# A change to a kernel

A Trainium2 kernel in raw Bass. Each change is traced through the code before it is run; then its result is given, and at the end why.

## The inputs

From the reference program:

~~~python
D_MODEL = 1024
BATCH = 1
SEQ = 256
DEPTH = 2
DEC_BATCH = 8
DEC_SEQ = 1
PAST_LEN = 256
PAGE_SIZE = 128
N_META = 16
N_EVEN = (DEPTH + 1) // 2
N_ODD = DEPTH // 2
D_SSM = D_MODEL // 2
SSM_GROUP = 16
N_SSM_GROUPS = D_SSM // SSM_GROUP
SSM_STATE = 64
N_HEADS = 8
HEAD_DIM = 64
D_ATT = N_HEADS * HEAD_DIM
N_IDX_HEADS = 8
IDX_DIM = 64
TOPK_MAX = 256
QBLOCK = 64
ROPE_THETA = 10000.0
POOL_WINDOWS = (2, 4, 8, 16)
POOL_GROUP_DIM = D_MODEL // len(POOL_WINDOWS)
POOL_HIST = max(POOL_WINDOWS) - 1
D_FF = 2816
N_EXPERTS = 8
TOP_K_EXPERTS = 2
D_FF_EXPERT = 3584
EPS = 1e-6
SPLITS = (D_SSM, D_SSM + D_ATT, D_SSM + 2 * D_ATT, D_SSM + 3 * D_ATT,
          D_SSM + 3 * D_ATT + N_IDX_HEADS * IDX_DIM,
          D_SSM + 3 * D_ATT + N_IDX_HEADS * IDX_DIM + IDX_DIM)
D_IN0 = SPLITS[-1] + N_IDX_HEADS
kernel_name = "hybrid_s5_dsa_pool_moe_step"
~~~

The reference program's inputs, by name, type and shape:

~~~text
x_prompt: float32 [1, 256, 1024]
x_sample: float32 [8, 1, 1024]
cache_k: float32 [1, 20, 128, 8, 64]
cache_v: float32 [1, 20, 128, 8, 64]
cache_kidx: float32 [1, 20, 128, 64]
page_table: int32 [8, 2]
state_ssm_re: float32 [1, 8, 32, 64]
state_ssm_im: float32 [1, 8, 32, 64]
state_pool: float32 [1, 8, 15, 1024]
meta_tokens: float32 [16, 1024]
norm_mix0: float32 [1, 1024]
w_in0: float32 [1, 1024, 2632]
q_norm: float32 [1, 64]
k_norm: float32 [1, 64]
ssm_lambda_re: float32 [1, 32, 64]
ssm_lambda_im: float32 [1, 32, 64]
ssm_log_dt: float32 [1, 32]
ssm_b_re: float32 [1, 32, 64, 16]
ssm_b_im: float32 [1, 32, 64, 16]
ssm_c_re: float32 [1, 32, 16, 64]
ssm_c_im: float32 [1, 32, 16, 64]
ssm_d: float32 [1, 512]
ssm_w_glu: float32 [1, 512, 512]
w_out0: float32 [1, 1024, 1024]
norm_ffn0: float32 [1, 1024]
ffn_w_gate: float32 [1, 1024, 2816]
ffn_w_up: float32 [1, 1024, 2816]
ffn_w_down: float32 [1, 2816, 1024]
norm_mix1: float32 [1, 1024]
pool_w: float32 [1, 4, 256, 256]
pool_scale: float32 [1, 1024]
norm_ffn1: float32 [1, 1024]
router_w: float32 [1, 1024, 8]
moe_w_gate: float32 [1, 8, 1024, 3584]
moe_w_up: float32 [1, 8, 1024, 3584]
moe_w_down: float32 [1, 8, 3584, 1024]
~~~

## The kernel

This version passes the check below. Parts that the changes do not touch are left out, as marked.

~~~python
import math
from contextlib import ExitStack
import numpy as np
import concourse.bass as bass
from concourse import mybir
F32 = mybir.dt.float32
I32 = mybir.dt.int32
U32 = mybir.dt.uint32
F32R = mybir.dt.float32r
ALU = mybir.AluOpType
ACT = mybir.ActivationFunctionType
AX = mybir.AxisListType
P = 128
D = 1024
C = D // P
NP_ = 272
NB = 8
T = NP_ + NB
TC = 3
TCN = [128, 128, 24]
QN = [128, 128, 16]
KN = [128, 256, 272]
H = 8
# ... lines 24 to 29 left out
FE = 3584
NE = 8
FC = FE // 512
# ... lines 33 to 39 left out
MAGIC = 12582912.0
WINDOWS = (2, 4, 8, 16)
NORM_AT = 1
# ... lines 43 to 49 stand in the diff
              ("c", NJ * 2 * 32)]
def offsets(cols):
    at, out = 0, {}
# ... lines 53 to 58 left out
PARAM_AT, PARAM_N = offsets(PARAM_COLS)
def shape_constants():
    c = np.zeros((P, CONST_N), np.float32)
    def put(name):
        a, n = CONST_AT[name]
        return c[:, a:a + n]
# ... lines 65 to 78 left out
    for tc in range(TC):
        t = tc * P + p
        init = np.where(np.arange(NP_)[None, :] <= t[:, None], 0.0, NEG)
        if tc == 2:
# ... lines 83 to 88 stand in the diff
        put("d8")[:, b * NB + b] = 1.0
        for half in range(2):
# ... lines 91 to 96 stand in the diff
MIXER_UNITS = ["u", "qi", "kw", "q", "k", "v", "glu", "wout0", "wout1"]
DENSE_UNITS = [f"ffn{i}" for i in range(FT // 2)] + [f"down{i}" for i in range(C)] + ["pool"]
UNITS = MIXER_UNITS + DENSE_UNITS
# ... lines 100 to 105 left out
def slot_before(n):
    earlier = [m for m in range(n) if slot_of(m) == slot_of(n)]
# ... lines 108 to 169 left out
def bank_uses(name):
    if name in SAMPLE_FILLS:
        return SAMPLE_FILLS.index(name) + 1
# ... lines 173 to 185 stand in the diff
PASSES_EXTRA = 4
PASSES = NE + PASSES_EXTRA
BLOCK = 1024
# ... lines 189 to 201 left out
PASS_BLOCKS = [(kind, j, q) for kind, j in PASS_UNITS for q in range(4)]
NBLK = len(PASS_BLOCKS)
PASS_BLOCK_AT = {b: n for n, b in enumerate(PASS_BLOCKS)}
# ... lines 205 to 212 stand in the diff
    with ExitStack() as ctx:
        sems = {}
        def sem(name):
            if name not in sems:
                sems[name] = ctx.enter_context(nc.semaphore(name))
            return sems[name]
        def sb(name, n, dt=F32):
            return ctx.enter_context(nc.sbuf_tensor(name, [P, n], dt))
        consts = sb("consts", CONST_KEPT)
        M2 = 14100
        small = sb("small", 1300)
        small_i = sb("small_i", 64, I32)
        expo = sb("expo", NJ, I32)
        with ExitStack() as early:
            low, params, xT, hT, ring = [early.enter_context(nc.sbuf_tensor(name, [P, n], F32)) for name, n in (
                ("low", M2), ("params", PARAM_N), ("xT", C * T), ("hT", C * T), ("ring", RING * SLOT))]
        WX_AT = PARAM_N - C * T
        UT_AT = SLOTS * SLOT + 2 * NJ * NP_ + 10 * NP_ + 2 * T + NB * 2 * HD + NB * 64 + T
        with ExitStack() as outs:
            qsr = outs.enter_context(nc.sbuf_tensor("qsr", [P, 2 * 512 + 32], F32R))
            outs.enter_context(nc.sbuf_tensor("under_wx", [P, M2 + WX_AT - 2 * 512 - 32], F32))
            wxr = outs.enter_context(nc.sbuf_tensor("wxr", [P, C * T], F32R))
            outs.enter_context(nc.sbuf_tensor("under_al", [P, PARAM_N - WX_AT + 4 * T], F32))
            alr = outs.enter_context(nc.sbuf_tensor("alr", [P, 4 * T], F32R))
            outs.enter_context(nc.sbuf_tensor("under_ul", [P, UT_AT], F32))
# ... lines 238 to 247 stand in the diff
        ybr = sb("ybr", 2 * D, F32R)
        sb("under_hT", PARAM_N + 2 * C * T - 2 * C * P - 2 * 2 * 512 - 2 * D)
        raw_w = sb("raw_w", PLACES * 2 * BLOCK)
        split = sb("split", PLACES * 2 * BLOCK, F32R)
        bank = [ctx.enter_context(nc.psum_tensor(f"bank{b}", [P, 512], F32)) for b in range(8)]
        bank_full = [sem(f"bank{b}_full") for b in range(8)]
        bank_free = [sem(f"bank{b}_free") for b in range(8)]
        slot_full = [sem(f"slot{s}_full") for s in range(SLOTS + 1)]
        def const(name):
            at, n = CONST_AT[name]
            return consts[:, at:at + n]
# ... lines 259 to 261 left out
        def carve(tensor, start):
            at = [start]
            def take(n):
                v = tensor[:, at[0]:at[0] + n]
                at[0] += n
                return v
# ... lines 268 to 277 left out
        tk, _ = carve(small, 0)
# ... lines 279 to 290 left out
        cur = tk(6)
        f16 = [tk(NJ) for _ in range(14)]
        tk, at = carve(low, 0)
# ... lines 294 to 325 left out
        tk, at = carve(ring, m1)
# ... lines 327 to 332 left out
        rope_c, rope_s = tabs[:, 0:T], tabs[:, T:2 * T]
        kin = tk(NB * 2 * HD).rearrange("p (b g d) -> p b g d", b=NB, g=2)
        qibd = tk(NB * 64)
# ... lines 336 to 341 left out
        tk, at = carve(ring, m1)
# ... lines 343 to 360 left out
        after = SLOT * RING - PLACES * 2 * BLOCK + FF_PLACES * 2 * BLOCK
# ... lines 362 to 364 left out
        tk, at = carve(low, 2 * FT * T)
# ... lines 366 to 368 left out
        tk, at = carve(low, 0)
# ... lines 370 to 372 left out
        tk, at = carve(low, FT * T + C * T + 6 * T)
# ... lines 374 to 381 left out
        hn4 = hnr[:, :].rearrange("p (r t d) -> p r t d", r=2, t=TC)
        pick = pickr[:, :].rearrange("p (t s) -> p t s", t=TC)
        yb3 = ybr[:, :].rearrange("p (r d) -> p r d", r=2)
        tk, at = carve(late, 0)
        acc = tk(TC * D).rearrange("p (t d) -> p t d", t=TC)
# ... lines 387 to 397 left out
        xrow = tk(D)
        sel, gate, slot_v, rk = [tk(TC * NE).rearrange("p (t e) -> p t e", t=TC) for _ in range(4)]
        pslot = tk((PASSES + 1) * TC).rearrange("p (i t) -> p i t", i=PASSES + 1)
        pgate = tk((PASSES + 1) * TC).rearrange("p (i t) -> p i t", i=PASSES + 1)
        pexp = tk(PASSES)
        cand = tk(TC * 16).rearrange("p (t b e) -> p t b e", t=TC, b=2)
        gcand = tk(TC * 16).rearrange("p (t b e) -> p t b e", t=TC, b=2)
        over, ranko = tk(16), tk(16)
# ... lines 406 to 411 stand in the diff
        g12 = tk(4 * TC).rearrange("p (k t) -> p k t", k=4)
# ... lines 413 to 418 stand in the diff
            eng.wait_ge(bank_free[bank_of(name)], bank_uses(name))
        def pass_filled(eng, name, i):
            b = PASS_BANK[name]
            eng.wait_ge(bank_full[b], FIRST_FILL[b] + len(PASS_FILLS[b]) * i + PASS_FILL_AT[name] + 1)
        def pass_emptied(eng, name, i):
            b = PASS_BANK[name]
            eng.wait_ge(bank_free[b], FIRST_FILL[b] + len(PASS_FILLS[b]) * i + PASS_FILL_AT[name] + 1)
        def past_filled(eng, name, i):
            b = PASS_BANK[name]
            assert PASS_FILL_AT[name] == len(PASS_FILLS[b]) - 1
            eng.wait_ge(bank_full[b], FIRST_FILL[b] + len(PASS_FILLS[b]) * i)
        def past_emptied(eng, name, i):
            b = PASS_BANK[name]
            assert PASS_FILL_AT[name] == len(PASS_FILLS[b]) - 1
            eng.wait_ge(bank_free[b], FIRST_FILL[b] + len(PASS_FILLS[b]) * i)
# ... lines 434 to 456 left out
        def _(sp):
            def to_slot(n, dst, src):
                sp.dma_start(dst, src).then_inc(slot_full[slot_of(n)], 16)
            def load_unit(n):
# ... lines 461 to 466 left out
                cols = {"u": 0, "q": 512, "k": 1024, "v": 1536, "qi": 2048}
# ... lines 468 to 489 left out
            sp.dma_start(pages[0:1, :], a["page_table"]).then_inc(sem("pages_in"), 16)
            sp.wait_ge(sem("x_in"), 16)
# ... lines 492 to 497 stand in the diff
                    for b in range(NB):
                        for g in range(2):
                            page = sp.value_load(pages[0:1, 2 * b + g:2 * b + g + 1], min_val=0, max_val=a["n_pool"] - 1)
# ... lines 501 to 508 left out
            sp.wait_ge(sem("rs_ready"), 2)
            sp.wait_ge(sem("last_state"), 1)
# ... lines 511 to 524 left out
            def expert_half(e, after, h):
                kind, j = PASS_UNITS[h // 2]
                k, s = h % 2, h % PLACES
                if kind == "down":
                    f = 4 * j + 2 * k
                    src = a["moe_down"].rearrange("e (f p) n -> p (e f) n", p=P)[:, bass.ds(e * (FE // P) + f, 2), :]
                else:
                    src = a["moe_" + kind][bass.ds(e, 1), k * 512:(k + 1) * 512, j * 512:(j + 1) * 512].rearrange(
# ... lines 533 to 553 left out
            sp.wait_ge(sem("count_ready"), 1)
# ... lines 555 to 571 left out
        def _(pool):
            done = [0]
            def link(ins):
                done[0] += 1
                ins.then_inc(sem("pool_step"), 1)
                pool.wait_ge(sem("pool_step"), done[0])
# ... lines 578 to 580 left out
            nc.gpsimd.memset(qibd, 0.0).then_inc(sem("zeroed"), 1)
# ... lines 582 to 651 left out
            for t in range(TC):
                pool.dma_start(o["kidx"][t * P:t * P + TCN[t], :], z3["kid"][0:TCN[t], t, :]).then_inc(sem("ki_out"), 16)
            filled(pool, ("y", 3))
            nc.gpsimd.memset(psbd, 0.0).then_inc(sem("probs_zeroed"), 1)
            for n in ("v", "k"):
                for t in range(TC):
                    name = (n if n == "v" else "kt", t)
                    emptied(pool, name)
                    pool.dma_start(o[n][t * P:t * P + TCN[t], :], z3[n][0:TCN[t], t, :]).then_inc(sem("kv_out"), 16)
            filled(pool, ("wout", C - 1))
            pool.dma_start(hist.rearrange("p c b r -> p (c b r)"), a["hist"]).then_inc(sem("hist_in"), 16)
            pool.wait_ge(sem("pooled"), len(WINDOWS))
            filled(pool, ("pool", C - 1))
# ... lines 665 to 670 stand in the diff
            def open_fill(name):
                if bank_uses(name) > 1:
                    pe.wait_ge(bank_free[bank_of(name)], bank_uses(name) - 1)
# ... lines 674 to 1074 left out
            def first_rows(half):
                b = PASS_BANK[("gather", half)]
                pe.wait_ge(bank_free[b], BEFORE_FILL[b])
# ... lines 1078 to 1080 left out
                last.then_inc(bank_full[b], 1)
            def first_turn(half):
                b = PASS_BANK[("gather", half)]
                pe.wait_ge(bank_free[b], BEFORE_FILL[b] + 1)
                for q in range(4):
# ... lines 1086 to 1091 stand in the diff
                    last = mm(bank[b][:, :], pickTr[:, t * P:(t + 1) * P], yb3[:, part, half * 512:(half + 1) * 512],
                              start=(part == 0), stop=(part == 1))
                last.then_inc(bank_full[b], 1)
# ... lines 1095 to 1097 left out
            pe.wait_ge(sem("pick_ready"), 1)
# ... lines 1099 to 1104 left out
            for half in range(2):
                b = PASS_BANK[("y", half)]
                pe.wait_ge(bank_free[b], BEFORE_FILL[b])
# ... lines 1108 to 1116 stand in the diff
                    return bank[b]
                def pfull(name):
                    return bank_full[PASS_BANK[name]]
                def split_mm(outs, n, xs):
# ... lines 1121 to 1123 left out
                    for hi, lo, out, cols, start, stop in xs:
# ... lines 1125 to 1130 left out
                        if stop:
                            last.then_inc(outs, 1) if not isinstance(outs, dict) else last.then_inc(outs[cols.start], 1)
# ... lines 1133 to 1142 left out
                def hidden_T(j):
                    out = open_pass(("hT", j))
                    pass_emptied(pe, ("up", j), i)
# ... lines 1146 to 1165 stand in the diff
                    last.then_inc(pfull(("gather", half)), 1)
                for half in range(2):
                    past_emptied(pe, ("gather", half), i)
                for kind, j in PASS_UNITS:
# ... lines 1170 to 1173 left out
                    for q in range(4):
                        if kind == "down":
                            down_block(j, q)
                        else:
                            split_mm(pfull((kind, j)), PASS_BLOCK_AT[(kind, j, q)],
                                     [(xg4[:, 0, c, :], xg4[:, 1, c, :], out[:, :], slice(512 * (c % 2), 512 * (c % 2) + 512),
# ... lines 1180 to 1210 stand in the diff
            A = nc.scalar.activation
            first = PARAM_AT["h0r"][0]
            act.dma_start(params[:, 0:first], a["params"][:, 0:first]).then_inc(sem("params_in"), 16)
# ... lines 1214 to 1220 left out
            def root(k):
                filled(act, f"norm{k}")
                A(std, ps(f"norm{k}")[:, 0:T], ACT.Sqrt, bias=eps, scale=1.0 / D).then_inc(free(f"norm{k}"), 1)
# ... lines 1224 to 1228 left out
            act.wait_ge(sem("zeroed"), 1)
# ... lines 1230 to 1488 left out
            A(g12[:, 1, :], g12[:, 0, :], ACT.Exp).then_inc(sem("router_exp"), 1)
# ... lines 1490 to 1494 left out
                        copy_out(("xn", t, i), acc[0:n, t, i * 512:(i + 1) * 512], ps(("xn", t, i))[0:n, :])
            token_copies((0, 1))
            for half in range(2):
                b = PASS_BANK[("gather", half)]
                act.wait_ge(bank_full[b], BEFORE_FILL[b] + 1)
                A(xrow[:, half * 512:(half + 1) * 512], bank[b][:, :], ACT.Copy).then_inc(bank_free[b], 1)
            for half in range(2):
                b = PASS_BANK[("gather", half)]
                act.wait_ge(bank_full[b], BEFORE_FILL[b] + 2)
# ... lines 1504 to 1528 stand in the diff
                    if kind == "gate" and q == 3:
                        if j >= 2:
                            pass_emptied(act, ("up", j - 2), i)
                        pass_filled(act, ("gate", j), i)
                        b = PASS_BANK[("gate", j)]
# ... lines 1534 to 1545 stand in the diff
                    if (kind, j, q) == ("down", FC - 2, 2):
                        hidden_high(FC - 1)
                if another:
                    for n in range(AHEAD):
                        high_part(i + 1, n)
            n_last = act.value_load(exp_i[0:1, PASSES + 1:PASSES + 2], min_val=NE - 1, max_val=PASSES - 1)
# ... lines 1552 to 1557 stand in the diff
                  ACT.Copy).then_inc(sem("high_copied"), 1)
        @block.vector
        def _(dve):
            TT, TS, STT = nc.vector.tensor_tensor, nc.vector.tensor_scalar, nc.vector.scalar_tensor_tensor
            done = [0]
            def link(ins):
                done[0] += 1
                ins.then_inc(sem("dve_step"), 1)
                dve.wait_ge(sem("dve_step"), done[0])
            def norm(k, g):
                emptied(dve, f"norm{k}")
                link(nc.vector.reciprocal(rs, std))
                for c in range(C):
                    STT(h3[:, c, :], x3[:, c, :], g[:, c:c + 1], rs, ALU.mult, ALU.mult).then_inc(sem("normed"), 1)
# ... lines 1572 to 1673 left out
            for name in FILLS[FILL_NO[("qi", 0)]:FILL_NO[LOOP_END]]:
# ... lines 1675 to 1677 left out
                elif kind in ("qis", "qs", "ks"):
                    filled(dve, name)
                    TT(zs[:, name[1], :], ps(name)[:, 0:T], rope_s, ALU.mult).then_inc(free(name), 1)
                    if name == ("qis", 3):
                        rotate(qiT3, 0, name).then_inc(sem("qi_ready"), 1)
                        dve.wait_ge(sem("qi_ready"), 1)
                        dve.wait_ge(sem("zeroed"), 1)
                        for hh in range(2):
# ... lines 1686 to 1691 stand in the diff
                        link(rotate(qT3, 1, name))
                        root_inverse("qn", 0)
# ... lines 1694 to 1696 left out
                elif kind == "kis":
                    filled(dve, name)
                    TT(zs[0:HD, 0, :], ps(name)[0:HD, 0:T], rope_s[0:HD, :], ALU.mult).then_inc(free(name), 1)
# ... lines 1700 to 1709 left out
                elif kind in ("qe", "ke"):
                    dst = qT3 if kind == "qe" else kT3
# ... lines 1712 to 1872 left out
                TT(ffa[:, f % 2, :], ps(("gate", f))[:, 0:T], rs, ALU.mult).then_inc(free(("gate", f)), 1)
# ... lines 1874 to 1877 left out
                TT(ffa[:, 2 + f % 2, :], ps(("up", f))[:, 0:T], rs, ALU.mult).then_inc(free(("up", f)), 1)
# ... lines 1879 to 1950 left out
            TT(sel, sel, const("valid")[:, 0:TC].unsqueeze(2).to_broadcast([P, TC, NE]), ALU.mult).then_inc(sem("picked"), 1)
            dve.wait_ge(sem("picked"), 1)
            dve.wait_ge(sem("hn_zeroed"), 1)
            for t in range(TC):
                for i in range(2):
                    n, cols = TCN[t], slice(i * 512, (i + 1) * 512)
                    dve.wait_ge(sem("hn_high"), 2 * t + i + 1)
                    low_rows = hn4[0:n, 1, t, cols] if t < 2 else hn4[LOW_ROWS:LOW_ROWS + n, 0, t, cols]
                    STT(low_rows, ps(("h2n", t, i))[0:n, :], token_rs[0:n, t:t + 1], hn4[0:n, 0, t, cols].bitcast(F32),
                        ALU.mult, ALU.subtract).then_inc(free(("h2n", t, i)), 1)
# ... lines 1961 to 1963 left out
            link(TS(slot_v, slot_v, -1.0, None, ALU.add))
            link(nc.vector.tensor_copy(slot_v[LOW_ROWS:LOW_ROWS + 24, 2, :], slot_v[0:24, 2, :]))
# ... lines 1966 to 1971 stand in the diff
            nc.vector.tensor_tensor_scan(ranko, ones[:, 0:16], over, 0.0, ALU.mult, ALU.add).then_inc(free("rank"), 1)
            emptied(dve, "rank")
            TS(exp_i[:, PASSES:PASSES + 1], ranko[:, 15:16], float(NE), None, ALU.add)
            TS(exp_i[:, PASSES + 1:PASSES + 2], ranko[:, 15:16], float(NE - 1), None, ALU.add).then_inc(sem("count_ready"), 1)
# ... lines 1976 to 1982 left out
            def gathered_low(half):
                cs = slice(4 * half, 4 * half + 4)
                dve.wait_ge(sem("high_copied"), half + 1)
                TT(xg4[:, 1, cs, :], bank[PASS_BANK[("gather", half)]][:, :].rearrange("p (c s) -> p c s", c=4),
                   xg4[:, 0, cs, :].bitcast(F32), ALU.subtract).then_inc(bank_free[PASS_BANK[("gather", half)]], 1)
            for k in range(4):
# ... lines 1989 to 1995 stand in the diff
                for t in range(TC):
                    sv_ = src[:, t, :, :].rearrange("p b e -> p (b e)").unsqueeze(1).to_broadcast([P, 4, 16])
# ... lines 1998 to 2009 stand in the diff
            nc.vector.tensor_copy(exp_i[:, 0:PASSES], pexp).then_inc(sem("passes_ready"), 1)
            dve.wait_ge(sem("passes_ready"), 1)
            def add_scattered(k, b):
                t, half = k // 2, k % 2
                n = TCN[t]
                dst = acc[0:n, t, half * 512:(half + 1) * 512]
# ... lines 2016 to 2048 stand in the diff
                    if kind == "gate" and q == 3 and j > 0:
                        hidden_low(j - 1)
                    if kind == "up" and q == 3:
                        pass_emptied(dve, ("gate", j), i)
                        pass_filled(dve, ("up", j), i)
                        if j >= 2:
# ... lines 2055 to 2087 stand in the diff
    def per_channel(v):
        return v.reshape(-1, P).T
    x = np.concatenate([i["meta_tokens"], i["x_prompt"][0], i["x_sample"][:, 0]], axis=0)
    p = np.zeros((P, PARAM_N), f)
    def put(name, v):
        at, n = PARAM_AT[name]
        p[:, at:at + n] = v.reshape(-1, n)
# ... lines 2095 to 2148 left out
~~~

## The check

Each version is built for the chip and then run in the instruction-level simulator with its race detector on. The run must end, and the outputs must be finite and agree with the reference within bounds. A version can fail by a data race, a semaphore race, a deadlock, NaN or inf, wrong values, a read of memory that it has not written, or a refusal by the build. The simulator fills memory that was never written with NaN and refuses most reads of bytes that still belong to an earlier tile.

## Change 1, to the kernel above

~~~diff
--- before.py
+++ after.py
@@ -43,7 +43,7 @@
 GELU_C = math.sqrt(2.0 / math.pi)
 CONST_COLS = [("ident", 128), ("ones", 128), ("tri", 128), ("iota", 128), ("swap", 128), ("hsel", 14),
               ("init", 816), ("rsel", 64), ("m24", 24), ("d8", 64), ("rw", 64), ("valid", 4),
-              ("ecol", 16), ("hmask", H), ("bsel", NB), ("rope_c", T), ("rope_s", T)]
+              ("ecol", 16), ("tok", 2 * TC + 1), ("hmask", H), ("bsel", NB), ("rope_c", T), ("rope_s", T)]
 PARAM_COLS = [("g_mix0", C), ("g_ffn0", C), ("g_mix1", C), ("g_ffn1", C), ("pool_scale", C),
               ("d_skip", 4), ("lam_re", NJ), ("lam_im", NJ), ("log_dt", NJ), ("qg", HD), ("kg", HD),
               ("router", C * NE), ("h0r", NJ * NB), ("h0i", NJ * NB), ("b", 4 * 2 * 128),
@@ -83,6 +83,8 @@
             init[32:40] = np.where(np.arange(NP_)[None, :] < SK, 0.0, NEG)
         put("init")[:, tc * NP_:(tc + 1) * NP_] = init
         put("valid")[:, tc] = t < T
+        put("tok")[:, tc] = np.where(t < T, t, 0)
+        put("tok")[:, TC + tc] = np.where(t < T, t - 2 * T, 0)
     for b in range(NB):
         put("rsel")[32 + b, b * H:(b + 1) * H] = 1.0
         put("m24")[b * H:(b + 1) * H, 16 + b] = 1.0
@@ -91,6 +93,7 @@
             put("bsel")[HD * half + b * H:HD * half + (b + 1) * H, b] = 1.0
     for g, w in enumerate(WINDOWS):
         put("rw")[:, g * 16:g * 16 + w - 1] = w * (1.0 / np.arange(1, w, dtype=np.float32))
+    put("tok")[:, 2 * TC] = 2 * T + p
     put("hmask")[:] = (p[:, None] % H == np.arange(H)[None, :])
     put("ecol")[:] = np.tile(np.arange(NE), 2)[None, :]
     return c
@@ -173,13 +176,15 @@
     return FILL_NO[name] // BANKS + 1
 PASS_FILLS = [[("gate", j) for j in range(0, FC, 2)], [("up", j) for j in range(0, FC, 2)],
               [("gate", j) for j in range(1, FC, 2)] + [("gather", 1)], [("up", j) for j in range(1, FC, 2)],
-              [("scatter", 1), ("scatter", 3), ("hT", 0), ("scatter", 5)] + [("hT", j) for j in range(1, FC)],
-              [("y", 0)], [("y", 1)],
-              [("scatter", k) for k in (0, 2, 4)] + ["pickT", ("rows", 0), ("rows", 1), ("gather", 0)]]
+              [("hT", j) for j in range(FC)], [("y", 0)], [("y", 1)], ["slots", ("gather", 0)]]
+LAST_FILLS = [len(names) for names in PASS_FILLS]
+LAST_FILLS[2] -= 1
+LAST_FILLS[7] = 1
 PASS_BANK = {name: b for b, names in enumerate(PASS_FILLS) for name in names}
 PASS_FILL_AT = {name: k for names in PASS_FILLS for k, name in enumerate(names)}
 BEFORE_FILL = [sum(bank_of(n) == b for n in FILLS) for b in range(BANKS)] + [len(SAMPLE_FILLS)]
-AHEAD_FILLS = {PASS_BANK[name]: k for name, k in ((("gather", 0), 2), (("gather", 1), 2), (("y", 0), 1), (("y", 1), 1))}
+AHEAD_FILLS = {PASS_BANK[name]: k for name, k in ((("gather", 0), 2), (("gather", 1), 2), (("y", 0), 1), (("y", 1), 1),
+                                                   (("hT", 0), 1))}
 FIRST_FILL = [n + AHEAD_FILLS.get(b, 0) for b, n in enumerate(BEFORE_FILL)]
 GATHER_PARTS = [(0, 0), (0, 1), (1, 0), (1, 1), (2, 0)]
 LOW_ROWS = 32
@@ -205,8 +210,8 @@
 PASS_HALVES = NBLK // 2
 RAW_USES = PASS_HALVES // PLACES
 FIRST_HIGH, FIRST_LOW = 3, 4
-HIGH_ORDER = ([("y", 0), ("y", 1)] + [("hT", j) for j in range(FC - 1)] + [("gather", 0), ("gather", 1)]
-              + [("hT", FC - 1)])
+HIGH_ORDER = [("hT", j) for j in range(FC - 1)] + [("gather", 0), ("gather", 1), ("hT", FC - 1)]
+LAST_HIGHS = [("hT", j) for j in range(FC)]
 LAST_BANKS = (7, 4, 0, 1, 2, 3)
 HIGH_AT = {name: k for k, name in enumerate(HIGH_ORDER)}
 def hybrid_step(nc, a, o):
@@ -238,10 +243,14 @@
             ulr = outs.enter_context(nc.sbuf_tensor("ulr", [P, 4 * T], F32R))
         with ExitStack() as middle:
             hffr = middle.enter_context(nc.sbuf_tensor("hffr", [P, 2 * FT * T], F32R))
+        LATE_N = M2 - 2 * TC * D - 2 * TC * P
+        with ExitStack() as moved:
+            rows_sum = moved.enter_context(nc.sbuf_tensor("rows_sum", [P, 2 * TC * D], F32))
+            moved.enter_context(nc.sbuf_tensor("under_y_row", [P, 2 * TC * P + LATE_N + 2 * C * P + 2 * 2 * 512], F32))
+            y_row = moved.enter_context(nc.sbuf_tensor("y_row", [P, D], F32))
         hnr = sb("hnr", 2 * TC * D, F32R)
         pickr = sb("pickr", TC * P, F32R)
         pickTr = sb("pickTr", TC * P, F32R)
-        LATE_N = M2 - 2 * TC * D - 2 * TC * P
         late = sb("late", LATE_N)
         xgr = sb("xgr", 2 * C * P, F32R)
         hbr = sb("hbr", 2 * 2 * 512, F32R)
@@ -406,6 +415,10 @@
         oh = tk(4 * 16).rearrange("p (k e) -> p k e", k=4)
         prod = tk(TC * 4 * 16).rearrange("p (t k e) -> p t k e", t=TC, k=4)
         idxf = tk(TC * 8).rearrange("p (t e) -> p t e", t=TC)
+        pdst = tk(PASSES * TC).rearrange("p (i t) -> p i t", i=PASSES)
+        dstv = tk(TC * NE).rearrange("p (t e) -> p t e", t=TC)
+        dcand = tk(TC * 16).rearrange("p (t b e) -> p t b e", t=TC, b=2)
+        dcur = tk(2 * TC).rearrange("p (t k) -> p t k", t=TC)
         oh1, oh2 = [tk(TC * NE).rearrange("p (t e) -> p t e", t=TC) for _ in range(2)]
         lgt = tk(TC * NE).rearrange("p (t e) -> p t e", t=TC)
         m8r = tk(TC * 8).rearrange("p (t e) -> p t e", t=TC)
@@ -413,6 +426,10 @@
         assert at[0] <= LATE_N, at
         exp_i, idx_u = small_i[:, 0:PASSES + 2], small_i[:, 16:40].bitcast(U32)
         pages = small_i[:, 48:64]
+        slots_now, slots_kept = small_i[:, 40:42], small_i[:, 42:43]
+        hn_rows = nc.dram_tensor("hn_rows", (T, D), F32).ap()
+        y_rows = nc.dram_tensor("y_rows", (2 * T + P, D), F32).ap()
+        rows4 = rows_sum[:, :].rearrange("p (r t d) -> p r t d", r=2, t=TC)
         def filled(eng, name):
             eng.wait_ge(bank_full[bank_of(name)], bank_uses(name))
         def emptied(eng, name):
@@ -492,6 +509,11 @@
             sp.wait_ge(sem("consts_in"), 16)
             for n in range(len(MIXER_UNITS) - 1):
                 load_unit(n)
+                if n == 3:
+                    sp.wait_ge(sem("zeroed"), 1)
+                    for h in range(2):
+                        sp.dma_start(y_rows[0:5 * P, h * 512:(h + 1) * 512].rearrange("(b p) n -> p b n", p=P),
+                                     qibd.unsqueeze(1).to_broadcast([P, 5, 512])).then_inc(sem("y_rows_zeroed"), 16)
                 if n == 2:
                     sp.dma_start(tabs, a["consts"][:, CONST_KEPT:]).then_inc(sem("tables_in"), 16)
                     sp.wait_ge(sem("pages_in"), 16)
@@ -665,6 +687,55 @@
             nc.gpsimd.memset(hn4[:, :, 2, :].bitcast(F32), 0.0).then_inc(sem("hn_zeroed"), 1)
             emptied(pool, "norm3")
             nc.gpsimd.memset(pickTr[:, :].bitcast(F32), 0.0).then_inc(sem("late_zeros"), 1)
+            for half in range(2):
+                b = PASS_BANK[("gather", half)]
+                pool.wait_ge(bank_full[b], BEFORE_FILL[b] + 1)
+            link(nc.gpsimd.tensor_copy(rows4[0:24, 1, 2, :], rows4[LOW_ROWS:LOW_ROWS + 24, 0, 2, :]))
+            for t in range(TC):
+                last = TT(rows4[0:TCN[t], 0, t, :], rows4[0:TCN[t], 0, t, :], rows4[0:TCN[t], 1, t, :], ALU.add)
+            last.then_inc(sem("rows_summed"), 1)
+            pool.wait_ge(sem("rows_summed"), 1)
+            for t in range(TC):
+                pool.dma_start(hn_rows[t * P:t * P + TCN[t], :], rows4[0:TCN[t], 0, t, :]).then_inc(sem("hn_out"), 16)
+            pool.wait_ge(sem("pages_in"), 16)
+            def wait_count(s, n):
+                pool.wait_ge(s, n)
+                pool.sem_inc(sem("pool_passed"))
+            nc.gpsimd.tensor_copy(slots_kept, const("tok")[:, 2 * TC:2 * TC + 1]).then_inc(sem("slots_moved"), 1)
+            pool.wait_ge(sem("slots_moved"), 1)
+            pool.wait_ge(sem("y_rows_zeroed"), 32)
+            pool.wait_ge(bank_free[PASS_BANK[("hT", 0)]], BEFORE_FILL[PASS_BANK[("hT", 0)]] + 1)
+            pool.wait_ge(sem("hn_out"), 16 * TC)
+            pool.wait_ge(sem("count_ready"), 1)
+            n_pass = pool.value_load(exp_i[0:1, PASSES:PASSES + 1], min_val=NE, max_val=PASSES)
+            n_last = pool.value_load(exp_i[0:1, PASSES + 1:PASSES + 2], min_val=NE - 1, max_val=PASSES - 1)
+            def scatter_rows(i):
+                for half in range(2):
+                    past_emptied(pool, ("y", half), i)
+                pool.sem_inc(sem("pool_passed"))
+                pool.indirect_dma_start(
+                    out=y_rows, out_offset=bass.IndirectOffsetOnAxis(ap=slots_kept.bitcast(U32), axis=0), in_=y_row[:, :],
+                    in_offset=None, bounds_check=2 * T + P - 1).then_inc(sem("y_out"), 16)
+            with pool.Fori(0, n_last) as i:
+                scatter_rows(i)
+                wait_count(sem("y_out"), 16 * i + 16)
+                nc.gpsimd.tensor_copy(slots_kept, slots_now[:, 1:2]).then_inc(sem("slots_moved"), 1)
+                wait_count(sem("slots_moved"), i + 2)
+                pass_emptied(pool, "slots", i)
+                for half in range(2):
+                    past_filled(pool, ("gather", half), i)
+                pool.sem_inc(sem("pool_passed"))
+                pool.indirect_dma_start(
+                    out=xrow, out_offset=None, in_=hn_rows,
+                    in_offset=bass.IndirectOffsetOnAxis(ap=slots_now[:, 0:1].bitcast(U32), axis=0),
+                    bounds_check=T - 1).then_inc(sem("rows_in"), 16)
+                wait_count(sem("rows_in"), 16 * i + 16)
+            scatter_rows(n_last)
+            wait_count(sem("y_out"), 16 * n_pass)
+            for k in range(2):
+                for t in range(TC):
+                    pool.dma_start(rows4[0:TCN[t], k, t, :], y_rows[k * T + t * P:k * T + t * P + TCN[t], :]
+                                   ).then_inc(sem("earlier_rows"), 16)
         @block.tensor
         def _(pe):
             mm = nc.tensor.matmul
@@ -1086,6 +1157,10 @@
                     cols = slice((4 * half + q) * P, (4 * half + q + 1) * P)
                     last = nc.tensor.transpose(bank[b][:, q * P:(q + 1) * P], xrow[:, cols], ident)
                 last.then_inc(bank_full[b], 1)
+            def slot_numbers(out):
+                for t in range(TC):
+                    last = mm(out[:, 0:2], pick[:, t, :].bitcast(F32), dcur[:, t, :], start=(t == 0), stop=(t == TC - 1))
+                return last
             def scatter_half(k, b):
                 t, half = k // 2, k % 2
                 for part in range(2):
@@ -1108,9 +1183,14 @@
                 for k in range(2):
                     last = mm(bank[b][:, k * 256:(k + 1) * 256], pickTr[:, 0:P], pickTr[:, 0:256], start=True, stop=True)
                 last.then_inc(bank_full[b], 1)
+            b = PASS_BANK[("hT", 0)]
+            pe.wait_ge(bank_free[b], BEFORE_FILL[b])
+            pe.wait_ge(sem("places_ready"), 1)
+            slot_numbers(bank[b]).then_inc(bank_full[b], 1)
             pe.wait_ge(sem("count_ready"), 1)
             n_pass = pe.value_load(exp_i[0:1, PASSES:PASSES + 1], min_val=NE, max_val=PASSES)
-            with pe.Fori(0, n_pass) as i:
+            n_last = pe.value_load(exp_i[0:1, PASSES + 1:PASSES + 2], min_val=NE - 1, max_val=PASSES - 1)
+            def one_pass(i, another):
                 def open_pass(name):
                     b = PASS_BANK[name]
                     pe.wait_ge(bank_free[b], FIRST_FILL[b] + len(PASS_FILLS[b]) * i + PASS_FILL_AT[name])
@@ -1146,20 +1226,9 @@
                     for f in range(4):
                         last = nc.tensor.transpose(out[:, f * P:(f + 1) * P], hb[:, j % 2, f * P:(f + 1) * P], ident)
                     last.then_inc(pfull(("hT", j)), 1)
-                def scatter_pair(t):
-                    for half in range(2):
-                        past_emptied(pe, ("y", half), i)
-                        open_pass(("scatter", 2 * t + half))
-                        scatter_half(2 * t + half, PASS_BANK[("scatter", 2 * t + half)])
-                def gather_rows(half):
-                    out = open_pass(("rows", half))
-                    for t, part in GATHER_PARTS:
-                        last = mm(out[:, :], pick[:, t, :], hn4[:, part, t, half * 512:(half + 1) * 512],
-                                  start=(t == 0 and part == 0), stop=(t == TC - 1))
-                    last.then_inc(pfull(("rows", half)), 1)
                 def turn_rows(half):
                     out = open_pass(("gather", half))
-                    pass_emptied(pe, ("rows", half), i)
+                    pe.wait_ge(sem("rows_in"), 16 * i + 16)
                     for q in range(4):
                         cols = slice((4 * half + q) * P, (4 * half + q + 1) * P)
                         last = nc.tensor.transpose(out[:, q * P:(q + 1) * P], xrow[:, cols], ident)
@@ -1180,31 +1249,27 @@
                                        c == 0, c == C - 1) for c in (2 * q, 2 * q + 1)])
                         if (kind, j, q) == ("down", FC - 2, 1):
                             hidden_T(FC - 1)
-                    if kind == "gate" and j == 0:
-                        scatter_pair(0)
-                    elif kind == "gate":
+                    if kind == "gate" and j:
                         hidden_T(j - 1)
-                    elif (kind, j) == ("up", 0):
-                        scatter_pair(1)
-                    elif (kind, j) == ("up", 1):
-                        scatter_pair(2)
-                    elif (kind, j) == ("down", 0):
-                        out = open_pass("pickT")
+                    elif (kind, j) == ("down", 2) and another:
+                        out = open_pass("slots")
+                        pe.wait_ge(sem("pick_ready"), i + 2)
+                        slot_numbers(out).then_inc(pfull("slots"), 1)
+                    elif (kind, j) == ("down", 2):
+                        out = open_pass("slots")
                         for t in range(TC):
                             last = nc.tensor.transpose(out[:, t * P:(t + 1) * P], pick[:, t, :].bitcast(F32), ident)
-                        last.then_inc(pfull("pickT"), 1)
-                    elif (kind, j) == ("up", FC - 1):
+                        last.then_inc(pfull("slots"), 1)
+                    elif (kind, j) == ("up", FC - 1) and another:
                         for half in range(2):
                             turn_rows(half)
-                    if (kind, j) == ("up", FC - 2):
-                        pe.wait_ge(sem("pick_ready"), i + 2)
-                        gather_rows(0)
-                    elif (kind, j) == ("gate", FC - 1):
-                        gather_rows(1)
+            with pe.Fori(0, n_last) as i:
+                one_pass(i, True)
+            one_pass(n_last, False)
             for half in range(2):
                 past_emptied(pe, ("y", half), n_pass)
             for k, b in enumerate(LAST_BANKS):
-                pe.wait_ge(bank_free[b], FIRST_FILL[b] + len(PASS_FILLS[b]) * n_pass)
+                pe.wait_ge(bank_free[b], FIRST_FILL[b] + len(PASS_FILLS[b]) * n_last + LAST_FILLS[b])
                 scatter_half(k, b)
         @block.scalar
         def _(act):
@@ -1504,25 +1569,26 @@
                 A(xg4[:, 0, 4 * half:4 * half + 4, :], bank[b][:, :].rearrange("p (c s) -> p c s", c=4),
                   ACT.Copy).then_inc(sem("high_copied"), 1)
             token_copies((2,))
+            def take_slots(numbers):
+                A(slots_now[:, 0:1], numbers[:, 0:1], ACT.Copy)
+                return A(slots_now[:, 1:2], numbers[:, 1:2], ACT.Identity, bias=const("tok")[:, 2 * TC:2 * TC + 1])
+            b = PASS_BANK[("hT", 0)]
+            act.wait_ge(bank_full[b], BEFORE_FILL[b] + 1)
+            take_slots(bank[b]).then_inc(bank_free[b], 1)
             act.wait_ge(sem("count_ready"), 1)
             n_pass = act.value_load(exp_i[0:1, PASSES:PASSES + 1], min_val=NE, max_val=PASSES)
             def one_pass(i, another):
-                def take(name, dst, src):
-                    pass_filled(act, name, i)
-                    A(dst, src, ACT.Copy).then_inc(bank_free[PASS_BANK[name]], 1)
                 def high_copy(name, dst, src):
                     pass_filled(act, name, i)
                     A(dst, src, ACT.Copy).then_inc(sem("high_copied"), 1)
                 def hidden_high(j):
                     high_copy(("hT", j), hb5[:, j % 2, 0, :, :],
                               bank[PASS_BANK[("hT", 0)]][:, :].rearrange("p (f s) -> p f s", f=4))
-                def y_high(half):
-                    A(yb3[:, 0, half * 512:(half + 1) * 512], bank[PASS_BANK[("y", half)]][:, :],
-                      ACT.Copy).then_inc(sem("high_copied"), 1)
+                act.wait_ge(sem("slots_moved"), i + 1)
                 for half in range(2):
                     past_filled(act, ("y", half), i)
-                for half in range(2):
-                    y_high(half)
+                    b = PASS_BANK[("y", half)]
+                    A(y_row[:, half * 512:(half + 1) * 512], bank[b][:, :], ACT.Copy).then_inc(bank_free[b], 1)
                 for n, (kind, j, q) in enumerate(PASS_BLOCKS):
                     if n + AHEAD < NBLK:
                         high_part(i, n + AHEAD)
@@ -1534,12 +1600,15 @@
                         A(th[:, j % 2, :], bank[b][:, :], ACT.Silu).then_inc(bank_free[b], 1)
                         if j > 0:
                             hidden_high(j - 1)
-                    if (kind, j, q) == ("down", 0, 3):
-                        take("pickT", pickTr[:, :], bank[PASS_BANK["pickT"]][:, 0:TC * P])
-                    if (kind, j, q) in (("gate", FC - 1, 0), ("up", FC - 1, 0)):
-                        half = int(kind == "up")
-                        take(("rows", half), xrow[:, half * 512:(half + 1) * 512], bank[PASS_BANK[("rows", half)]][:, :])
-                    if (kind, j, q) == ("down", FC - 2, 0):
+                    if (kind, j, q) == ("gate", 4, 0):
+                        pass_filled(act, "slots", i)
+                        b = PASS_BANK["slots"]
+                        if another:
+                            act.wait_ge(sem("slots_moved"), i + 2)
+                            take_slots(bank[b]).then_inc(bank_free[b], 1)
+                        else:
+                            A(pickTr[:, :], bank[b][:, 0:TC * P], ACT.Copy).then_inc(bank_free[b], 1)
+                    if (kind, j, q) == ("down", FC - 2, 0) and another:
                         for half in range(2):
                             high_copy(("gather", half), xg4[:, 0, 4 * half:4 * half + 4, :],
                                       bank[PASS_BANK[("gather", half)]][:, :].rearrange("p (c s) -> p c s", c=4))
@@ -1552,6 +1621,7 @@
             with act.Fori(0, n_last) as i:
                 one_pass(i, True)
             one_pass(n_last, False)
+            act.wait_ge(sem("y_out"), 16 * n_pass)
             for half in range(2):
                 past_filled(act, ("y", half), n_pass)
                 A(yb3[:, 0, half * 512:(half + 1) * 512], bank[PASS_BANK[("y", half)]][:, :],
@@ -1686,6 +1756,7 @@
                             half = slice(HD * hh, HD * hh + HD)
                             for c in range(4):
                                 at = 2 * c + hh
+                                dve.wait_ge(sem("y_rows_zeroed"), 32)
                                 last = nc.vector.tensor_copy(qibd[0:HD, at:at + 72 * (NB - 1) + 1:72], qiT3[half, c, NP_:T])
                         last.then_inc(sem("sample_index_q"), 1)
                     elif name == ("qs", 3):
@@ -1966,6 +2037,11 @@
             for t in range(TC):
                 last = TS(pick[:, t, :], iota, slot_v[:, t, 0:1], None, ALU.is_equal)
             last.then_inc(sem("pick_ready"), 1)
+            link(STT(dstv, oh2, float(T), const("tok")[:, TC:2 * TC].unsqueeze(2).to_broadcast([P, TC, NE]), ALU.mult, ALU.add))
+            link(TT(dstv, dstv, slot_v, ALU.subtract))
+            link(nc.vector.memset(dstv[LOW_ROWS:2 * LOW_ROWS, 2, :], 0.0))
+            nc.vector.tensor_copy(dcur[:, :, 0:1], const("tok")[:, 0:TC].unsqueeze(2))
+            nc.vector.tensor_copy(dcur[:, :, 1:2], dstv[:, :, 0:1]).then_inc(sem("places_ready"), 1)
             ov2 = over.rearrange("p (b e) -> p b e", b=2)
             for b in range(2):
                 link(TS(ov2[:, b, :], rp[:, TC, :], 128.0 * (b + 1), None, ALU.is_gt))
@@ -1989,7 +2065,6 @@
                 link(STT(oh[:, k, :], ranko, float(k + 1), over, ALU.is_equal, ALU.mult))
             for b in range(2):
                 link(TS(cand[:, :, b, :], slot_v, -128.0 * (b + 1), None, ALU.add))
-                link(nc.vector.tensor_copy(gcand[:, :, b, :], gate))
             nc.vector.memset(pgate[:, 0:1, :], 0.0)
             nc.vector.memset(pslot[:, PASSES:PASSES + 1, :], -1.0)
             def pass_table(dst, src, first):
@@ -1998,12 +2073,15 @@
                     link(TT(prod[:, t, :, :], sv_, oh, ALU.mult))
                 link(nc.vector.tensor_reduce(dst[:, NE:PASSES, :].rearrange("p i t -> p t i"), prod, AX.X, ALU.add))
                 link(nc.vector.tensor_copy(dst[:, 0:NE, :].rearrange("p e t -> p t e"), first))
-            pass_table(pslot[:, 0:PASSES, :], cand, slot_v)
             gathered_low(0)
             gathered_low(1)
             for n in range(FIRST_LOW, AHEAD):
                 low_part(0, n)
-            pass_table(pgate[:, 1:PASSES + 1, :], gcand, gate)
+            pass_table(pslot[:, 0:PASSES, :], cand, slot_v)
+            for b in range(2):
+                link(TS(dcand[:, :, b, :], dstv, 128.0 * (b + 1), None, ALU.add))
+            pass_table(pdst, dcand, dstv)
+            link(nc.vector.memset(pdst[LOW_ROWS:2 * LOW_ROWS, :, 2:3], 0.0))
             link(TT(prod[:, 0, :, :], const("ecol").unsqueeze(1).to_broadcast([P, 4, 16]), oh, ALU.mult))
             link(nc.vector.tensor_copy(pexp[:, 0:NE], iota[:, 0:NE]))
             link(nc.vector.tensor_reduce(pexp[:, NE:PASSES], prod[:, 0, :, :], AX.X, ALU.add))
@@ -2016,33 +2094,32 @@
                 return STT(dst, bank[b][0:n, :], cur[0:n, TC + t:TC + t + 1], dst, ALU.mult, ALU.add)
             def one_pass(i, another):
                 def low_copy(name, dst, src, high):
-                    dve.wait_ge(sem("high_copied"), len(HIGH_ORDER) * i + (2 + HIGH_AT[name] + 1))
+                    at = HIGH_AT[name] if another else LAST_HIGHS.index(name)
+                    dve.wait_ge(sem("high_copied"), len(HIGH_ORDER) * i + (2 + at + 1))
                     TT(dst, src, high.bitcast(F32), ALU.subtract).then_inc(bank_free[PASS_BANK[name]], 1)
                 def hidden_low(j):
                     low_copy(("hT", j), hb5[:, j % 2, 1, :, :],
                              bank[PASS_BANK[("hT", 0)]][:, :].rearrange("p (f s) -> p f s", f=4), hb5[:, j % 2, 0, :, :])
-                def add_pair(t):
-                    for half in range(2):
-                        pass_filled(dve, ("scatter", 2 * t + half), i)
-                        b = PASS_BANK[("scatter", 2 * t + half)]
-                        add_scattered(2 * t + half, b).then_inc(bank_free[b], 1)
-                for half in range(2):
-                    cols = slice(half * 512, (half + 1) * 512)
-                    low_copy(("y", half), yb3[:, 1, cols], bank[PASS_BANK[("y", half)]][:, :], yb3[:, 0, cols])
-                nc.vector.tensor_copy(cur[:, 0:TC].unsqueeze(1), pslot[:, bass.ds(i + 1, 1), :])
-                nc.vector.tensor_copy(cur[:, TC:2 * TC].unsqueeze(1), pgate[:, bass.ds(i, 1), :]).then_inc(sem("pass_cols"), 1)
-                dve.wait_ge(sem("pass_cols"), i + 1)
+                def add_earlier(k, t):
+                    n = TCN[t]
+                    return STT(acc[0:n, t, :], rows4[0:n, k, t, :], g12[0:n, 2 + k, t:t + 1], acc[0:n, t, :], ALU.mult, ALU.add)
+                earlier = {("gate", 2, 0): (0, 0), ("up", 2, 0): (1, 0), ("down", 1, 0): (0, 1), ("gate", 3, 0): (1, 1),
+                           ("up", 3, 0): (0, 2), ("down", 2, 0): (1, 2)}
                 for n, (kind, j, q) in enumerate(PASS_BLOCKS):
                     if n + AHEAD < NBLK:
                         low_part(i, n + AHEAD)
-                    if (kind, j, q) == ("up", 0, 0):
-                        add_pair(0)
-                    if (kind, j, q) == ("gate", 1, 0):
-                        add_pair(1)
-                    if (kind, j, q) == ("down", 0, 0):
-                        add_pair(2)
-                    if (kind, j, q) == ("gate", 3, 0):
-                        pass_filled(dve, "pickT", i)
+                    if (kind, j, q) in earlier and not another:
+                        k, t = earlier[(kind, j, q)]
+                        dve.wait_ge(sem("earlier_rows"), 16 * 2 * TC)
+                        if k:
+                            dve.wait_ge(sem("earlier_added"), 2 * t + 1)
+                        add_earlier(k, t).then_inc(sem("earlier_added"), 1)
+                    if (kind, j, q) == ("gate", 3, 0) and another:
+                        pass_filled(dve, ("hT", 0), i)
+                        nc.vector.tensor_copy(dcur[:, :, 1:2], pdst[:, bass.ds(i + 1, 1), :].rearrange("p i t -> p t i"))
+                        nc.vector.tensor_copy(cur[:, 0:TC].unsqueeze(1), pslot[:, bass.ds(i + 1, 1), :]
+                                              ).then_inc(sem("pass_cols"), 1)
+                        dve.wait_ge(sem("pass_cols"), i + 1)
                         for t in range(TC):
                             last = TS(pick[:, t, :], iota, cur[:, t:t + 1], None, ALU.is_equal)
                         last.then_inc(sem("pick_ready"), 1)
@@ -2055,33 +2132,38 @@
                             pass_filled(dve, ("hT", j - 2), i)
                         b = PASS_BANK[("up", j)]
                         TT(hb[:, j % 2, :], th[:, j % 2, :], bank[b][:, :], ALU.mult).then_inc(bank_free[b], 1)
-                    if (kind, j, q) == ("down", FC - 2, 0):
+                    if (kind, j, q) == ("down", FC - 2, 0) and another:
                         for half in range(2):
                             cs = slice(4 * half, 4 * half + 4)
                             low_copy(("gather", half), xg4[:, 1, cs, :],
                                      bank[PASS_BANK[("gather", half)]][:, :].rearrange("p (c s) -> p c s", c=4), xg4[:, 0, cs, :])
                     if (kind, j, q) == ("down", FC - 2, 2):
                         hidden_low(FC - 1)
-                for k in (2 * TC - 2, 2 * TC - 1):
-                    pass_emptied(dve, ("scatter", k), i)
                 if another:
                     for n in range(AHEAD):
                         low_part(i + 1, n)
+            for t in range(TC):
+                for i in range(2):
+                    emptied(dve, ("xn", t, i))
             dve.wait_ge(sem("count_ready"), 1)
             n_pass = dve.value_load(exp_i[0:1, PASSES:PASSES + 1], min_val=NE, max_val=PASSES)
             n_last = dve.value_load(exp_i[0:1, PASSES + 1:PASSES + 2], min_val=NE - 1, max_val=PASSES - 1)
             with dve.Fori(0, n_last) as i:
                 one_pass(i, True)
             one_pass(n_last, False)
+            for b in range(2):
+                link(nc.vector.tensor_copy(gcand[:, :, b, :], gate))
+            pass_table(pgate[:, 1:PASSES + 1, :], gcand, gate)
+            dve.wait_ge(sem("earlier_added"), 2 * TC)
             for half in range(2):
                 cols = slice(half * 512, (half + 1) * 512)
-                dve.wait_ge(sem("high_copied"), len(HIGH_ORDER) * n_pass + (2 + half + 1))
+                dve.wait_ge(sem("high_copied"), len(HIGH_ORDER) * n_last + (2 + len(LAST_HIGHS) + half + 1))
                 TT(yb3[:, 1, cols], bank[PASS_BANK[("y", half)]][:, :], yb3[:, 0, cols].bitcast(F32),
                    ALU.subtract).then_inc(bank_free[PASS_BANK[("y", half)]], 1)
             nc.vector.tensor_copy(cur[:, TC:2 * TC].unsqueeze(1), pgate[:, bass.ds(n_pass, 1), :]).then_inc(sem("pass_cols"), 1)
-            dve.wait_ge(sem("pass_cols"), n_pass + 1)
+            dve.wait_ge(sem("pass_cols"), n_pass)
             for k, b in enumerate(LAST_BANKS):
-                dve.wait_ge(bank_full[b], FIRST_FILL[b] + len(PASS_FILLS[b]) * n_pass + 1)
+                dve.wait_ge(bank_full[b], FIRST_FILL[b] + len(PASS_FILLS[b]) * n_last + (LAST_FILLS[b] + 1))
                 add_scattered(k, b).then_inc(sem("rows_done"), 1)
 def pack_inputs(i):
     f = np.float32
~~~

### Trace

1. The hunks in order.
   - `CONST_COLS` gains `tok` (7 columns), filled with t, t-2T and 2T+p.
   - `PASS_FILLS` loses scatter, rows and pickT. Bank 4 holds hT 0..6, bank 7 holds slots and gather 0, and `LAST_FILLS` is added.
   - `HIGH_ORDER` loses y, and `LAST_HIGHS` is added.
   - `rows_sum` is laid over `hnr` and `y_row` over `ybr`.
   - `late` gains pdst, dstv, dcand and dcur; `small_i` columns 40:43 become slots; two DRAM tensors appear.
   - SP zeroes `y_rows` from `qibd`.
   - Pool sums rows, writes `hn_rows`, and loops over scatter and gather.
   - PE, ACT and DVE passes are rewritten to match.

2. Constants. `tok` stands before `rope_c`, and the rope tables begin at `CONST_KEPT`, so `tok` lies in the kept part whether that boundary is at hmask or at rope_c. Growth is 28 bytes per partition. `late` grows by 36+24+48+6 = 114 columns, checked by `assert at[0] <= LATE_N`, with LATE_N = 14100-6144-768 = 7188. The other carves are partly left out, so that sum cannot be formed.

3. Overlays. `rows_sum` is 6144 wide, as `hnr` is. The filler, 768+LATE_N+2048+2048, spans pickr, pickTr, late, xgr and hbr, so `y_row` starts exactly at `ybr`. Who writes the bytes of `rows4` before the first read? hn4 does, under `hnr`; row block (1,2) is covered by the memset `hn4[:, :, 2, :]`, and then rows 0:24 by the link copy from rows 32:56. Pool waits for both banks' `BEFORE_FILL[b] + 1`, which PE raises after its last read of hn4 in `first_rows`. The three adds are in place, `rows_summed` is awaited before the DMAs, and the copy into 0:24 is linked, which meets the Trainium skill's GPSIMD warning about partitions written by another core. `TT` on Pool is bound, if anywhere, in unprinted lines.

4. Zeroing. T = 280, so `y_rows` has 688 rows and 640 are zeroed; reads reach only row 559. `qibd` is 512 wide, matching `[P, 5, 512]`. Could DVE overwrite qibd during the DMA? `dve.wait_ge(sem("y_rows_zeroed"), 32)` takes the full count of both DMAs, as the DMA page of the Trainium skill demands. SP's wait on `zeroed` depends on an early Pool memset.

5. Slot arithmetic. For a token in slot s, `dstv` = t-2T + T*oh2 - s; ACT adds 2T+p with p = s, giving t or T+t. An empty slot gives 2T+p, a distinct trash row, and gathers token 0. For t = 2 the duplicated pick rows 32..55 would count twice: tok is 0 there, and `dstv` and `pdst` are memset on 32:64. Later passes use slot-128(b+1), and dcand adds 128(b+1). The values are small integers through an F32 matmul. Every destination within a scatter is unique, so repeated indices do not arise.

6. Bank 4. FIRST = BEFORE+1, covering the early `slot_numbers`, freed by `take_slots`. Pass i fills hT at FIRST+7i+j, freed by `hidden_low`. At the end PE waits FIRST+7n_last+7, which holds. Bank 7: two fills in each looped pass, one in the last, and `LAST_FILLS[7] = 1`. Bank 2: gates 1, 3, 5 plus gather 1, and 3 in the last. Banks 0, 1, 3 give 4, 4, 3.

7. y banks. FIRST = BEFORE+1 through the zero fill. Pass 0: ACT waits for FIRST, copies zeros, and frees to FIRST; Pool's `past_emptied` at i = 0 wants FIRST. Middle pass i = 4: FIRST+4 everywhere. End: ACT copies have freed FIRST+n_last, DVE's last subtraction makes FIRST+n_pass, and PE waits for that.

8. Can ACT overwrite `y_row` while the scatter reads it? Pass i waits `slots_moved` ≥ i+1. The count is 1 initially, and i+2 only after `y_out` 16i+16 in iteration i. At i = 7 ACT needs 8, raised in iteration 6 after scatter 6. The last overlay write, yb3 part 0, follows `act.wait_ge(sem("y_out"), 16 * n_pass)`; n_last+1 = n_pass scatters exist.

9. Slots. ACT rewrites `slots_now` in pass i after `slots_moved` i+2, hence after slots_kept took the old values and after Pool waited for gather i-1. Scatter i uses slots_kept of pass i-1, which matches the y it moves. Pool gathers after `pass_emptied("slots", i)`, and after `past_filled` shows PE finished the old xrow: i = 0 wants BEFORE+2 on both banks. PE's `turn_rows` waits `rows_in` 16i+16.

10. Is there a cycle? In pass i, DVE sets pick at gate 3 after hT 0; PE fills slots at down 2 with `pick_ready` i+2; ACT empties it at gate 4, needing scatter i, which needs only ACT's start-of-pass copy; Pool gathers; PE turns at up 6. Each edge points backwards. The `pass_filled(hT 0)` wait also orders the dcur and pick rewrite behind PE's previous slot matmul: the initial one for i = 0, and down 2 of pass i-1 otherwise. The unit order is read from the earlier-add table and the AHEAD uses.

11. `high_copied`: 2 at first, then 9 per looped pass (hT 0..5, two gathers, hT 6). The last pass has 7, then y. DVE waits 9n_last+2+7+half+1, which agrees. `pass_cols` rises once per looped pass, and the final copy makes n_last+1 = n_pass, as awaited. Index i+1 ≤ 11 stays inside pdst.

12. Earlier rows. Pool waits `y_out` 16n_pass, then six DMAs raise 96, which DVE awaits in the last pass. That write into rows4 follows `hn_out` 48. The adds run (0,0),(1,0),(0,1),(1,1),(0,2),(1,2); the k = 1 waits 1, 3, 5 match, and the end waits 6. The new `emptied` waits on xn protect acc. The last pass's own rows are still zero in `y_rows` and enter through pgate, so none is counted twice.

13. pickTr in the last pass: pick holds pass n_last, PE transposes into bank 7, ACT copies and frees, and PE's scatter waits on that bank. pgate is built after the loop from gate and oh, which no printed line alters; no printed link sits inside the loop to upset `dve_step`.

14. Weighing. No printed count, index or overlay disagrees. The riskiest new access is ACT's write of `y_row`/yb3 beside the Pool scatter, closed by `slots_moved` and the final `y_out` wait. Residual doubt lies in unprinted definitions and builder acceptance of the new Pool instructions. The forecast is that it passes.

Verdict before the run: it passes the check (chance of passing: 80 in 100).

### Result

The version read memory that it had not written, or went out of bounds.

~~~text
RuntimeError: Attempt to read data for sbuf tensor rows_sum (id: 23) accessed memory that's potentially conflicting with
  - hnr (line 225, 
~~~

## Trying a fix

The message refuses a read through `rows_sum` (id 23) because the bytes still belong to `hnr`. Line 225 goes with `hnr`: by count it is the return line in `sb`, which allocates that tensor. The message is cut there. The change lays `rows_sum` over `hnr`, yet all row data, high, low and zeros, was written through `hn4`, a view of `hnr`. After Pool's two bank waits, its first access is the added `tensor_copy` from `rows4[LOW_ROWS:LOW_ROWS + 24, 0, 2, :]`, and no write through `rows_sum` precedes it. The sums read `rows4` in the same way. Step 3 matched addresses and write order but not the owning tensor. A repair must keep copy, sums and `hn_rows` stores on `hn4` with `bitcast(F32)`. Mending the copy alone leaves the sums faulty. `rows4` then starts with the `earlier_rows` DMAs, which write every row that `add_earlier` reads.

~~~diff
--- before.py
+++ after.py
@@ -691,11 +691,12 @@
                 b = PASS_BANK[("gather", half)]
                 pool.wait_ge(bank_full[b], BEFORE_FILL[b] + 1)
-            link(nc.gpsimd.tensor_copy(rows4[0:24, 1, 2, :], rows4[LOW_ROWS:LOW_ROWS + 24, 0, 2, :]))
+            link(nc.gpsimd.tensor_copy(hn4[0:24, 1, 2, :].bitcast(F32), hn4[LOW_ROWS:LOW_ROWS + 24, 0, 2, :].bitcast(F32)))
             for t in range(TC):
-                last = TT(rows4[0:TCN[t], 0, t, :], rows4[0:TCN[t], 0, t, :], rows4[0:TCN[t], 1, t, :], ALU.add)
+                last = TT(hn4[0:TCN[t], 0, t, :].bitcast(F32), hn4[0:TCN[t], 0, t, :].bitcast(F32),
+                          hn4[0:TCN[t], 1, t, :].bitcast(F32), ALU.add)
             last.then_inc(sem("rows_summed"), 1)
             pool.wait_ge(sem("rows_summed"), 1)
             for t in range(TC):
-                pool.dma_start(hn_rows[t * P:t * P + TCN[t], :], rows4[0:TCN[t], 0, t, :]).then_inc(sem("hn_out"), 16)
+                pool.dma_start(hn_rows[t * P:t * P + TCN[t], :], hn4[0:TCN[t], 0, t, :].bitcast(F32)).then_inc(sem("hn_out"), 16)
             pool.wait_ge(sem("pages_in"), 16)
             def wait_count(s, n):
~~~

Copy, sums and stores now read `hnr` bytes under their own tensor, and `rows_sum` is written by DMA before DVE reads it. `y_row` is already written by ACT before each scatter. No address, count or space total moves, and the memset of `hn4` already uses a bitcast destination. The risk is a second fault hidden behind this early stop: the indirect DMAs, semaphore ordering in the Pool loop, or values in unprinted rows of `oh2`. That keeps the odds moderate. Chance of passing: 72 in 100.

The patched version was refused by the build.

~~~text
DOES NOT COMPILE: [INTERNAL_ERROR] [NCC_INLA001] Unhandled exception with message: === BIR verification failed ===
Reason: Instruction output is consumed by FP32r matmult I-4975 but is not rounded to FP32r
Instruction: I-1824
Opcode: TensorCopy
Instruction Source: (TensorCopy: I-1824)Source Kernel "kernel:"File "kernel.py",line 693
Output index: 0
Argument AP:
Access Pattern: [[6144,24],[1,1024]]
Offset: 5120
Memory Location: {hnr}@SB<0,28992>(128x24576)#Internal DebugInfo: <hnr||[128, 6144]>
[cut]
~~~

### A second try, on top of the first

The run shows that the first patch fell short: its sources were right, but it wrote plain F32 results into `hnr`. The build names `TensorCopy` I-1824, which writes 24 rows of 1024 at offset 5120 of `{hnr}`. With a row of 6144, that is 3072 + 2 * 1024, so `hn4[0:24, 1, 2, :]`. FP32r matmul I-4975 consumes that tensor, and the bitcast output is not rounded. The three sums, also written through `bitcast(F32)`, make the same slip. The message is cut after its `Memory Location` line. Outputs must be plain F32 in `rows_sum`, while sources written through `hn4` stay read there. Rounding the sums instead could lose the low part. Hence the copy and sums write `rows4`, the last sum reads the copied rows from `rows4`, and the stores read `rows4`.

~~~diff
--- before.py
+++ after.py
@@ -691,12 +691,12 @@
                 b = PASS_BANK[("gather", half)]
                 pool.wait_ge(bank_full[b], BEFORE_FILL[b] + 1)
-            link(nc.gpsimd.tensor_copy(hn4[0:24, 1, 2, :].bitcast(F32), hn4[LOW_ROWS:LOW_ROWS + 24, 0, 2, :].bitcast(F32)))
+            link(nc.gpsimd.tensor_copy(rows4[0:24, 1, 2, :], hn4[LOW_ROWS:LOW_ROWS + 24, 0, 2, :].bitcast(F32)))
             for t in range(TC):
-                last = TT(hn4[0:TCN[t], 0, t, :].bitcast(F32), hn4[0:TCN[t], 0, t, :].bitcast(F32),
-                          hn4[0:TCN[t], 1, t, :].bitcast(F32), ALU.add)
+                low_rows = hn4[0:TCN[t], 1, t, :].bitcast(F32) if t < 2 else rows4[0:TCN[t], 1, t, :]
+                last = TT(rows4[0:TCN[t], 0, t, :], hn4[0:TCN[t], 0, t, :].bitcast(F32), low_rows, ALU.add)
             last.then_inc(sem("rows_summed"), 1)
             pool.wait_ge(sem("rows_summed"), 1)
             for t in range(TC):
-                pool.dma_start(hn_rows[t * P:t * P + TCN[t], :], hn4[0:TCN[t], 0, t, :].bitcast(F32)).then_inc(sem("hn_out"), 16)
+                pool.dma_start(hn_rows[t * P:t * P + TCN[t], :], rows4[0:TCN[t], 0, t, :]).then_inc(sem("hn_out"), 16)
             pool.wait_ge(sem("pages_in"), 16)
             def wait_count(s, n):
~~~

No Pool compute writes plain F32 into `hnr` except the older zero fills. Each read uses the tensor through which its bytes were last written: `hn4` for sources, `rows4` for copied rows and sums. The sums start on the same bytes under two names, which is safe if ownership moves by byte after the read. That assumption is one risk; the untested Pool loop and its indirect DMAs are the other. Counts and space are unchanged. Chance of passing: 73 in 100.

The patched version passed the check.

The passing run confirms that `hn4` sources with `rows4` outputs satisfy both simulator and build, and that ownership allows an in-place sum under two names. The copy and sums touch the same bytes in the same order as before, so the patch quiets the check and gives up nothing. The first cause's "must keep copy, sums and `hn_rows` stores on `hn4`" is false: the passing version stores from `rows4`. That high rows were written through `hn4` rests on left-out lines. The patched version was not run on a chip.

## Why change 1 failed

The rule that decides the case comes from the check's own statement: the simulator refuses most reads of bytes that still belong to an earlier tile. A second tensor over the same bytes owns them only once something is written under its name. Before the change no second name was involved: PE's row gather read `hn4` itself.

The first patch met a second rule, of the build: what a copy or sum writes into a tensor that an FP32r matmul consumes must be rounded to FP32r, so a plain F32 copy or sum belongs in a plain F32 tensor.

On a chip the two views name the same addresses, `[P, 2 * TC * D]` at 4 bytes each, and as far as the printed lines show the bank waits order the reads after the writes, so likely only the checker objects. Not run on a chip.

The trace in hindsight. Step 3 went wrong. It asked "Who writes the bytes of `rows4` before the first read?", answered "hn4 does, under `hnr`", and closed the matter on geometry and ordering. It assumed that bytes written through one tensor may be read through another on the same address. The overlay `y_row` over `ybr` is different: ACT writes `y_row` before Pool's scatter reads it, and `yb3` is written before PE reads it.

Step 3 is right that the three adds are in place, but they carry the same fault: for t = 0 and 1 both inputs are `hn4` data, and for t = 2 the first input is. Step 14's "No printed count, index or overlay disagrees" falls with it. Its doubt about "builder acceptance of the new Pool instructions" was not borne out: the patched version builds and passes with them, and the build's one refusal was of plain F32 output that the first patch put into `hnr`.

To carry over. When a change gives already written SBUF bytes a second tensor name, check for each read that the same name wrote those bytes first; correct addresses and ordered waits do not satisfy this simulator's ownership check. When mending it, check the output's name too: a copy or sum into a tensor that an FP32r matmul consumes must be written rounded to FP32r, while the F32 zero fills through `bitcast(F32)` in this kernel pass the build.
